# A change to a kernel

A Trainium2 kernel in Tile. Each change is traced through the code before it is run; then its result is given, and at the end why.

## The inputs

From the reference program:

~~~python
D_MODEL = 4096
BATCH = 1
SEQ = 512
DEPTH = 1
N_MIXERS = 2
HEAD_DIM = 64
N_Q_HEADS = D_MODEL // HEAD_DIM
N_KV_HEADS = N_Q_HEADS // 8
GROUP = N_Q_HEADS // N_KV_HEADS
ATTN_INNER = N_Q_HEADS * HEAD_DIM
KV_DIM = N_KV_HEADS * HEAD_DIM
ATTN_IN_COLS = 2 * ATTN_INNER + 2 * KV_DIM
WINDOW = 128
BLOCK = 128
CONV_INNER = D_MODEL
CONV_WIDTH = 31
CONV_IN_COLS = 3 * CONV_INNER
N_ATTN_LAYERS = (DEPTH + N_MIXERS - 1) // N_MIXERS
N_CONV_LAYERS = DEPTH // N_MIXERS
EPS = 1e-5
kernel_name = "hybrid_swa_sink_conformer_conv"
_drawn_inputs = setup_inputs
def setup_inputs(seed: int = 0) -> dict:
    key = jax.random.key(seed)
    ks = jax.random.split(key, 18)
    nrm = jax.random.normal
    NA, NC = N_ATTN_LAYERS, N_CONV_LAYERS
    return {
        "x": nrm(ks[0], (BATCH, SEQ, D_MODEL), jnp.float32),
        "norm_g": 1.0 + 0.01 * nrm(ks[1], (DEPTH, D_MODEL), jnp.float32),
        "attn_w_in": nrm(ks[2], (NA, D_MODEL, ATTN_IN_COLS), jnp.float32) * D_MODEL ** -0.5,
        "attn_b_in": 0.01 * nrm(ks[3], (NA, ATTN_IN_COLS), jnp.float32),
        "attn_sinks": 0.5 * nrm(ks[4], (NA, N_Q_HEADS), jnp.float32),
        "attn_w_out": nrm(ks[5], (NA, ATTN_INNER, D_MODEL), jnp.float32) * ATTN_INNER ** -0.5,
        "attn_b_out": 0.01 * nrm(ks[6], (NA, D_MODEL), jnp.float32),
        "conv_w_in": nrm(ks[7], (NC, D_MODEL, CONV_IN_COLS), jnp.float32) * D_MODEL ** -0.5,
        "conv_b_in": 0.01 * nrm(ks[8], (NC, CONV_IN_COLS), jnp.float32),
        "conv_dw_w": nrm(ks[9], (NC, CONV_WIDTH, CONV_INNER), jnp.float32) * CONV_WIDTH ** -0.5,
        "conv_dw_b": 0.01 * nrm(ks[10], (NC, CONV_INNER), jnp.float32),
        "conv_ln_g": 1.0 + 0.01 * nrm(ks[11], (NC, CONV_INNER), jnp.float32),
        "conv_ln_b": 0.01 * nrm(ks[12], (NC, CONV_INNER), jnp.float32),
        "conv_w_out": nrm(ks[13], (NC, CONV_INNER, D_MODEL), jnp.float32) * CONV_INNER ** -0.5,
        "conv_b_out": 0.01 * nrm(ks[14], (NC, D_MODEL), jnp.float32),
        "final_g": 1.0 + 0.01 * nrm(ks[15], (D_MODEL,), jnp.float32),
    }
def setup_inputs(seed=0):
    import zlib
    import numpy as np
    out = dict(_drawn_inputs(seed))
    spreads = {}
    factors = {'norm_g': 8.0,
     'attn_b_in': 8.0,
     'attn_sinks': 64.0,
     'attn_b_out': 200.0,
     'final_g': 180.856}
    for name, (base, spread) in spreads.items():
        noise = np.random.default_rng([zlib.crc32(name.encode()), seed]).standard_normal(out[name].shape)
        drawn = base * np.exp(spread * noise) if base else spread * noise
        out[name] = __import__('jax').numpy.asarray(drawn.astype(out[name].dtype))
    for name, factor in factors.items():
        out[name] = (out[name] * factor).astype(out[name].dtype)
    return out
~~~

## The kernel

This version passes the check below.

~~~python
from contextlib import ExitStack
import concourse.bass as bass
import concourse.tile as tile
from concourse import mybir
from concourse.masks import make_identity
from concourse._compat import with_exitstack
F32 = mybir.dt.float32
F32R = mybir.dt.float32r
I32 = mybir.dt.int32
AF = mybir.ActivationFunctionType
ALU = mybir.AluOpType
AX = mybir.AxisListType
P = 128
D = 4096
S = 512
HD = 64
NH = 64
NG = 8
KT = D // P
NB = S // P
KC = 4
NC = KT // KC
TPG = 9
NT = NG * TPG
CW = 512
NCC = D // CW
EPS = 1e-5
SCALE = HD ** -0.5
BIG = -3.0e38
RAW = 5
WB = 4
@with_exitstack
def hybrid_block_kernel(
    ctx: ExitStack,
    tc: tile.TileContext,
    x: bass.AP,
    xT: bass.AP,
    norm_g: bass.AP,
    w_in: bass.AP,
    b_in: bass.AP,
    sinks: bass.AP,
    w_out: bass.AP,
    b_out: bass.AP,
    final_g: bass.AP,
    out: bass.AP,
):
    nc = tc.nc
    PS = bass.MemoryType.PSUM
    const = ctx.enter_context(tc.tile_pool(name="const", bufs=1))
    ps_m = ctx.enter_context(tc.tile_pool(name="ps_m", bufs=4, space=PS))
    wpool = ctx.enter_context(tc.tile_pool(name="wpool", bufs=1))
    xg = ctx.enter_context(tc.tile_pool(name="xg", bufs=1))
    small = ctx.enter_context(tc.tile_pool(name="small", bufs=1))
    dram = ctx.enter_context(tc.tile_pool(name="dram", bufs=1, space=bass.MemoryType.DRAM))
    ident = const.tile([P, P], F32, name="ident")
    make_identity(nc, ident)
    mask = const.tile([P, 2, P], F32, name="mask")
    nc.gpsimd.memset(mask, 1.0)
    nc.gpsimd.affine_select(
        out=mask, in_=mask, pattern=[[0, 2], [-1, P]], compare_op=ALU.is_ge,
        fill=0.0, base=0, channel_multiplier=1,
    )
    ones = const.tile([P, P], F32, name="ones")
    nc.vector.memset(ones, 1.0)
    gcol = const.tile([P, KT], F32, name="gcol")
    nc.gpsimd.dma_start(gcol, norm_g)
    bcol = const.tile([P, NT], F32, name="bcol")
    nc.gpsimd.dma_start(bcol, b_in)
    sink = const.tile([P, NH], F32, name="sink")
    nc.gpsimd.dma_start(sink, sinks.broadcast_to([P, NH]))
    nsink = const.tile([P, NH], F32, name="nsink")
    nc.vector.tensor_scalar_mul(nsink, sink, -1.0)
    rbc = const.tile([P, S], F32, name="rbc")
    def mm(*a, **k):
        tc.keep_in_program_order(nc.tensor.matmul(*a, **k))
    def tr(*a, **k):
        tc.keep_in_program_order(nc.tensor.transpose(*a, **k))
    clock = [0, 0]
    due = []
    def at(slot, fn):
        due.append((slot, len(due), fn))
    def tick():
        clock[0] += 1
        for item in sorted(d for d in due if d[0] <= clock[0]):
            due.remove(item)
            item[2]()
    gT = dram.tile([KT, P, S], F32, name="gT")
    def split(src, hi, lo):
        nc.scalar.copy(hi, src)
        nc.vector.tensor_tensor(lo, src, hi.bitcast(F32), op=ALU.subtract)
    def rsqrt(v, y, n):
        a = small.tile([P, n], F32, name="rs_a", tag="rs_a", bufs=2)
        nc.scalar.activation(a, v, AF.Sqrt)
        nc.vector.reciprocal(y, a)
        nc.vector.tensor_tensor(a, y, y, op=ALU.mult)
        nc.vector.tensor_tensor(a, a, v, op=ALU.mult)
        nc.vector.tensor_scalar(a, a, -0.5, 1.5, op0=ALU.mult, op1=ALU.add)
        nc.vector.tensor_tensor(y, y, a, op=ALU.mult)
    def load_w(src):
        raw = wpool.tile([P, CW], F32, name="raw", tag="raw", bufs=RAW)
        nc.sync.dma_start(raw, src)
        hi = wpool.tile([P, CW], F32R, name="whi", tag="whi", bufs=WB)
        lo = wpool.tile([P, CW], F32R, name="wlo", tag="wlo", bufs=WB)
        split(raw, hi, lo)
        return hi, lo
    HS = S // 2
    KG = 8
    gs = {}
    yacc = [None, None]
    def load_g(half, kc):
        gh = xg.tile([P, KG, HS], F32R, name=f"gh{half}_{kc}", tag="hi", bufs=8)
        gl = xg.tile([P, KG, HS], F32R, name=f"gl{half}_{kc}", tag="lo", bufs=8)
        gs[half, kc] = gh, gl
        for j in range(0, KG, 2):
            raw = wpool.tile([P, 2, HS], F32, name="graw", tag="raw", bufs=RAW)
            kt = kc * KG + j
            nc.sync.dma_start(
                raw, gT[kt:kt + 2, :, half * HS:(half + 1) * HS].rearrange("k p s -> p k s")
            )
            split(raw, gh[:, j:j + 2, :], gl[:, j:j + 2, :])
    def mm_out(half, cc):
        for tb in range(2):
            yacc[tb] = ps_m.tile([P, CW], F32, name="acc")
        for kt in range(KT):
            if kt == 18 and (half, cc) == (0, 0):
                load_g(0, 3)
            if kt == 8 and half == 0 and 2 <= cc < 6:
                load_g(1, cc - 2)
            wh, wl = load_w(w_out[cc, kt])
            for tb in range(2):
                ts = slice(tb * P, (tb + 1) * P)
                h, l = (t[:, kt % KG, ts] for t in gs[half, kt // KG])
                mm(yacc[tb], h, wh, start=(kt == 0), stop=False)
                mm(yacc[tb], h, wl, start=False, stop=False)
                mm(yacc[tb], l, wh, start=False, stop=(kt == KT - 1))
            if kt % 2:
                tick()
    with ExitStack() as ph:
        att = ph.enter_context(tc.tile_pool(name="att", bufs=1))
        ps_s = ph.enter_context(tc.tile_pool(name="ps_s", bufs=2, space=PS))
        ps_t = ph.enter_context(tc.tile_pool(name="ps_t", bufs=1, space=PS))
        ps_o = ph.enter_context(tc.tile_pool(name="ps_o", bufs=1, space=PS))
        xh = [None] * NC
        xl = [None] * NC
        def load_x(kc):
            xh[kc] = xg.tile([P, KC, S], F32R, name=f"xh{kc}", tag="hi", bufs=8)
            xl[kc] = xg.tile([P, KC, S], F32R, name=f"xl{kc}", tag="lo", bufs=8)
            for j in range(KC):
                kt = kc * KC + j
                raw = wpool.tile([P, S], F32, name="xraw", tag="raw", bufs=RAW)
                nc.sync.dma_start(raw, xT[kt])
                nc.scalar.activation(xh[kc][:, j, :], raw, AF.Copy, scale=gcol[:, kt:kt + 1])
                nc.vector.scalar_tensor_tensor(
                    xl[kc][:, j, :], raw, gcol[:, kt:kt + 1], xh[kc][:, j, :].bitcast(F32),
                    op0=ALU.mult, op1=ALU.subtract,
                )
        def mm_chunk(acc, t, kc):
            wh, wl = load_w(w_in[t, kc])
            for j in range(KC):
                h, l = wh[:, j * P:(j + 1) * P], wl[:, j * P:(j + 1) * P]
                xhj, xlj = xh[kc][:, j, :], xl[kc][:, j, :]
                mm(acc, h, xhj, start=(kc == 0 and j == 0), stop=False)
                mm(acc, h, xlj, start=False, stop=False)
                mm(acc, l, xhj, start=False, stop=(kc == NC - 1 and j == KC - 1))
        def scaled(acc, tag="tmp"):
            t = att.tile([P, S], F32, name=tag, tag=tag, bufs=2)
            nc.vector.tensor_tensor(t, acc, rbc, op=ALU.mult)
            return t
        def norm_row():
            W = 512
            ssq = small.tile([P, NB, D // W], F32, name="ssq")
            for b in range(NB):
                for c in range(D // W):
                    xr = att.tile([P, W], F32, name="xr", tag="tmp", bufs=2)
                    nc.gpsimd.dma_start(xr, x[b * P:(b + 1) * P, c * W:(c + 1) * W])
                    nc.scalar.activation(xr, xr, AF.Square, accum_out=ssq[:, b, c:c + 1])
            v = small.tile([P, NB], F32, name="v4")
            nc.vector.tensor_reduce(v, ssq, axis=AX.X, op=ALU.add)
            nc.vector.tensor_scalar(v, v, 1.0 / D, EPS, op0=ALU.mult, op1=ALU.add)
            r = small.tile([P, NB], F32, name="r4")
            rsqrt(v, r, NB)
            pr = ps_t.tile([P, S], F32, name="pr", tag="pt")
            for b in range(NB):
                rb = small.tile([P, P], F32, name="rb", tag="rb", bufs=2)
                nc.vector.tensor_scalar_mul(rb, ones, r[:, b:b + 1])
                mm(pr[:, b * P:(b + 1) * P], rb, ident, start=True, stop=True)
            nc.vector.tensor_copy(rbc, pr)
        def kv_tile(g, acc):
            t = g * TPG
            b = bcol[:, t:t + 1]
            tmp = scaled(acc)
            kh = att.tile([P, S], F32R, name="kh", tag="kh", bufs=1)
            kl = att.tile([P, S], F32R, name="kl", tag="kl", bufs=1)
            nc.scalar.activation(kh[0:HD], tmp[0:HD], AF.Identity, bias=b[0:HD])
            nc.vector.scalar_tensor_tensor(
                kl[0:HD], tmp[0:HD], b[0:HD], kh[0:HD].bitcast(F32), op0=ALU.add, op1=ALU.subtract
            )
            nc.scalar.copy(kh[HD:P], kh[0:HD].bitcast(F32))
            nc.vector.tensor_copy(kl[HD:P], kl[0:HD].bitcast(F32))
            vT = att.tile([P, S], F32, name="vT", tag="tmp", bufs=2)
            nc.scalar.activation(vT[HD:P], tmp[HD:P], AF.Identity, bias=b[HD:P])
            vv = att.tile([P, NB, 2, HD], F32R, name="vv", tag="vv", bufs=2)
            def values():
                pv = ps_t.tile([P, NB, HD], F32, name="pv", tag="pt")
                for n in range(NB):
                    tr(pv[:, n, :], vT[HD:P, n * P:(n + 1) * P], ident[HD:P, HD:P])
                nc.scalar.copy(vv[:, :, 0, :], pv)
                nc.vector.tensor_tensor(
                    vv[:, :, 1, :], pv, vv[:, :, 0, :].bitcast(F32), op=ALU.subtract
                )
            at(clock[0] + 2, values)
            return kh, kl, vv
        def q_tile(g, p, acc):
            t = g * TPG + 1 + 2 * p
            b = bcol[:, t:t + 1]
            tmp = scaled(acc)
            q2 = att.tile([P, 2, S], F32R, name="q2", tag="q2", bufs=2)
            lo, hi = slice(0, HD), slice(HD, P)
            for h, own, other in ((0, lo, hi), (1, hi, lo)):
                nc.scalar.activation(q2[own, h, :], tmp[own], AF.Identity, bias=b[own])
                nc.vector.scalar_tensor_tensor(
                    q2[other, h, :], tmp[own], b[own], q2[own, h, :].bitcast(F32),
                    op0=ALU.add, op1=ALU.subtract,
                )
            return q2
        def scores(g, p, n, q2, kh, kl):
            hh = g * NG + 2 * p
            ps = ps_s.tile([P, 2, 2, P], F32, name="ps")
            for h in range(2):
                qb = q2[:, h, n * P:(n + 1) * P]
                o = ps[:, h, :, :] if n else ps[:, h, 1, :]
                ks = slice((n - 1) * P, (n + 1) * P) if n else slice(0, P)
                mm(o, qb, kh[:, ks], start=True, stop=False)
                mm(o, qb, kl[:, ks], start=False, stop=True)
            sm = ps[:, :, 0, :]
            if n == 0:
                nc.vector.memset(sm, BIG)
            nc.vector.copy_predicated(sm, mask.bitcast(I32), ps[:, :, 1, :])
            nm = small.tile([P, 2], F32, name="nm", tag="nm", bufs=3)
            nc.vector.tensor_reduce(nm, sm, axis=AX.X, op=ALU.max, negate=True)
            nc.vector.scalar_tensor_tensor(
                nm, nm, SCALE, nsink[:, hh:hh + 2], op0=ALU.mult, op1=ALU.min
            )
            es = small.tile([P, 2], F32, name="es", tag="es", bufs=3)
            nc.vector.tensor_tensor(es, nm, sink[:, hh:hh + 2], op=ALU.add)
            pr = att.tile([P, 2, P], F32, name="prob", tag="prob", bufs=3)
            den = small.tile([P, 2], F32, name="den", tag="den", bufs=3)
            for h in range(2):
                nc.scalar.activation(
                    pr[:, h, :], ps[:, h, 0, :], AF.Exp, bias=nm[:, h:h + 1], scale=SCALE,
                    accum_out=den[:, h:h + 1],
                )
            nc.scalar.activation(es, es, AF.Exp)
            nc.vector.tensor_tensor(den, den, es, op=ALU.add)
            nc.vector.reciprocal(den, den)
            for h in range(2):
                nc.vector.tensor_scalar_mul(pr[:, h, :], pr[:, h, :], den[:, h:h + 1])
            return pr
        def turn(n, pr):
            pt = ps_t.tile([P, 2, P], F32, name="pt", tag="pt")
            for h in range(2):
                tr(pt[:, h, :], pr[:, h, :], ident)
            ph_ = att.tile([P, 2, P], F32R, name="ph", tag="ph", bufs=2)
            pl_ = att.tile([P, 2, P], F32, name="pl", tag="pl", bufs=2)
            nc.scalar.copy(ph_, pt)
            nc.vector.tensor_tensor(pl_, pt, ph_.bitcast(F32), op=ALU.subtract)
            parts = []
            for cur in ((True, False) if n else (True,)):
                for src in (ph_.bitcast(F32), pl_):
                    w = att.tile([P, 2, P], F32R, name="pw", tag="pw", bufs=8)
                    nc.gpsimd.affine_select(
                        out=w, in_=src, fill=0.0,
                        pattern=[[0, 2], [1 if cur else -1, P]],
                        compare_op=ALU.is_ge if cur else ALU.is_gt,
                        base=0, channel_multiplier=-1 if cur else 1,
                    )
                    parts.append((n if cur else n - 1, w))
            return parts
        def attend(po, parts, vv):
            for i, (blk, w) in enumerate(parts):
                mm(po, vv[:, blk, :, :], w, start=(i == 0), stop=(i == len(parts) - 1))
        LAG, STEP = 2, 3
        def pair(g, p, q2, kh, kl, vv, then):
            o = att.tile([P, S], F32, name="o", tag="o", bufs=2)
            lo, hi = slice(0, HD), slice(HD, P)
            po = [None]
            def first(n):
                pr = scores(g, p, n, q2, kh, kl)
                at(clock[0] + LAG, lambda: second(n, pr))
            def second(n, pr):
                parts = turn(n, pr)
                at(clock[0] + LAG, lambda: third(n, parts))
            def third(n, parts):
                if n % 2 == 0:
                    po[0] = ps_o.tile([P, 2, 2, P], F32, name="po")
                attend(po[0][:, n % 2], parts, vv)
                if n % 2 == 0:
                    return
                ov = o.rearrange("p (m n q) -> p m n q", m=NB // 2, q=P)[:, n // 2]
                for h, own, other in ((0, lo, hi), (1, hi, lo)):
                    ot = att.tile([P, 2, P], F32, name="ot", tag="ot", bufs=2)
                    nc.scalar.copy(ot[own], po[0][other, :, h, :])
                    nc.vector.tensor_tensor(ov[own], po[0][own, :, h, :], ot[own], op=ALU.add)
                if n == NB - 1:
                    then(o)
            for n in range(NB):
                clock[1] = max(clock[1] + STEP, clock[0] + LAG)
                at(clock[1], lambda n=n: first(n))
        def gate(g, p, acc):
            t = g * TPG + 2 + 2 * p
            z = scaled(acc, "z")
            nc.scalar.activation(z, z, AF.Silu, bias=bcol[:, t:t + 1])
            return z
        def finish(g, p, o, z):
            nc.vector.tensor_tensor(o, o, z, op=ALU.mult)
            nc.gpsimd.dma_start(gT[g * 4 + p], o)
        class Group:
            pass
        def evacuate(t, acc):
            g, i = divmod(t, TPG)
            if i == 0:
                st.kv = kv_tile(g, acc)
                return
            p = (i - 1) // 2
            have = st.have.setdefault(t - (i - 1) % 2, {})
            def both(**k):
                have.update(k)
                if len(have) == 2:
                    finish(g, p, have["o"], have["z"])
            if i % 2:
                pair(g, p, q_tile(g, p, acc), *st.kv, lambda o: both(o=o))
            else:
                both(z=gate(g, p, acc))
        st = Group()
        st.have = {}
        NPRE = 4
        accs = [ps_m.tile([P, S], F32, name="acc") for _ in range(NPRE)]
        for kc in range(NC):
            load_x(kc)
            for t in range(NPRE):
                mm_chunk(accs[t], t, kc)
        norm_row()
        for t in range(NPRE):
            evacuate(t, accs[t])
        for t in range(NPRE, NT):
            acc = ps_m.tile([P, S], F32, name="acc")
            for kc in range(NC):
                mm_chunk(acc, t, kc)
                if t == NT - 1 and 0 < kc < 4:
                    load_g(0, kc - 1)
                tick()
            evacuate(t, acc)
        mm_out(0, 0)
        while due:
            tick()
    outp = ctx.enter_context(tc.tile_pool(name="outp", bufs=1))
    for half in range(2):
        ys = [outp.tile([P, D], F32, name=f"y{tb}", tag="y", bufs=2) for tb in range(2)]
        ssq = [small.tile([P, NCC], F32, name=f"sq{tb}", tag="sq", bufs=4) for tb in range(2)]
        for cc in range(NCC):
            cs = slice(cc * CW, (cc + 1) * CW)
            bo = outp.tile([P, CW], F32, name="bo", tag="bo", bufs=2)
            nc.gpsimd.dma_start(bo, b_out[:, cs].broadcast_to([P, CW]))
            fg = outp.tile([P, CW], F32, name="fg", tag="fg", bufs=2)
            nc.gpsimd.dma_start(fg, final_g[:, cs].broadcast_to([P, CW]))
            xbs = []
            for tb in range(2):
                r0 = half * HS + tb * P
                xb = outp.tile([P, CW], F32, name="xb", tag="xb", bufs=3)
                nc.gpsimd.dma_start(xb, x[r0:r0 + P, cs])
                nc.gpsimd.tensor_tensor(xb, xb, bo, op=ALU.add)
                xbs.append(xb)
            if (half, cc) != (0, 0):
                mm_out(half, cc)
            for tb in range(2):
                y = ys[tb][:, cs]
                nc.vector.tensor_tensor(xbs[tb], yacc[tb], xbs[tb], op=ALU.add)
                nc.vector.tensor_tensor(y, xbs[tb], fg, op=ALU.mult)
                nc.scalar.activation(
                    xbs[tb], xbs[tb], AF.Square, accum_out=ssq[tb][:, cc:cc + 1]
                )
        for tb in range(2):
            r0 = half * HS + tb * P
            v = small.tile([P, 1], F32, name="v1", tag="v1", bufs=2)
            nc.vector.tensor_reduce(v, ssq[tb], axis=AX.X, op=ALU.add)
            nc.vector.tensor_scalar(v, v, 1.0 / D, EPS, op0=ALU.mult, op1=ALU.add)
            r = small.tile([P, 1], F32, name="r1", tag="r1", bufs=2)
            rsqrt(v, r, 1)
            for c in range(4):
                cs = slice(c * (D // 4), (c + 1) * (D // 4))
                if c % 2:
                    nc.scalar.mul(ys[tb][:, cs], ys[tb][:, cs], r)
                else:
                    nc.vector.tensor_scalar_mul(ys[tb][:, cs], ys[tb][:, cs], r)
                nc.sync.dma_start(out[r0:r0 + P, cs], ys[tb][:, cs])
def _columns():
    cols = []
    for g in range(NG):
        cols += range(D + g * HD, D + (g + 1) * HD)
        cols += range(D + NG * HD + g * HD, D + NG * HD + (g + 1) * HD)
        for p in range(4):
            c = g * 512 + p * P
            cols += range(c, c + P)
            cols += range(D + 2 * NG * HD + c, D + 2 * NG * HD + c + P)
    return cols
def kernel(x, norm_g, attn_w_in, attn_b_in, attn_sinks, attn_w_out, attn_b_out, final_g, **_):
    import numpy as np
    import concourse.bacc as bacc
    from concourse.bass_utils import run_bass_kernel_spmd
    cols = _columns()
    x2 = np.ascontiguousarray(x[0])
    w = np.asarray(attn_w_in)[0][:, cols]
    arrays = {
        "x": x2,
        "xT": np.ascontiguousarray(x2.T).reshape(KT, P, S),
        "norm_g": np.ascontiguousarray(np.asarray(norm_g)[0].reshape(KT, P).T),
        "w_in": np.ascontiguousarray(
            w.reshape(NC, KC, P, NT, P).transpose(3, 0, 2, 1, 4)
        ).reshape(NT, NC, P, KC * P),
        "b_in": np.ascontiguousarray(np.asarray(attn_b_in)[0][cols].reshape(NT, P).T),
        "sinks": np.ascontiguousarray(np.asarray(attn_sinks)[0])[None],
        "w_out": np.ascontiguousarray(
            np.asarray(attn_w_out)[0].reshape(KT, P, NCC, CW).transpose(2, 0, 1, 3)
        ),
        "b_out": np.ascontiguousarray(np.asarray(attn_b_out)[0])[None],
        "final_g": np.ascontiguousarray(final_g)[None],
    }
    nc = bacc.Bacc("TRN2", target_bir_lowering=False, num_devices=1)
    args = [
        nc.dram_tensor(f"in_{k}", a.shape, mybir.dt.from_np(a.dtype), kind="ExternalInput").ap()
        for k, a in arrays.items()
    ]
    y = nc.dram_tensor("out_y", (S, D), F32, kind="ExternalOutput").ap()
    with tile.TileContext(nc, schedule_with_timeline_sim=True) as tc:
        hybrid_block_kernel(tc, *args, y)
    r = run_bass_kernel_spmd(nc, [{f"in_{k}": a for k, a in arrays.items()}], core_ids=[0])
    return r.results[0]["out_y"].reshape(1, S, D)
~~~

## The check

Each version is built for the chip and then run in the instruction-level simulator with its race detector on. The run must end, and the outputs must be finite and agree with the reference within bounds. A version can fail by a data race, a semaphore race, a deadlock, NaN or inf, wrong values, a read of memory that it has not written, or a refusal by the build. The simulator fills memory that was never written with NaN and refuses most reads of bytes that still belong to an earlier tile. Tile gives a tile its slot at its first write; tiles of one tag take their slots in the order in which the code first writes them, while other ready work may be reordered; a deadlock over slots is found when the kernel is built.

## Change 1, to the kernel above

~~~diff
--- before.py
+++ after.py
@@ -22,13 +22,16 @@
 NC = KT // KC
 TPG = 9
 NT = NG * TPG
+QH = P // 2
+TILES = ("kv", "q0", "q1", "z0", "q2", "z1", "q3", "z2", "z3")
 CW = 512
 NCC = D // CW
 EPS = 1e-5
 SCALE = HD ** -0.5
 BIG = -3.0e38
-RAW = 5
+RAW = 6
 WB = 4
+HOLD = 16
 @with_exitstack
 def hybrid_block_kernel(
     ctx: ExitStack,
@@ -54,31 +57,40 @@
     dram = ctx.enter_context(tc.tile_pool(name="dram", bufs=1, space=bass.MemoryType.DRAM))
     ident = const.tile([P, P], F32, name="ident")
     make_identity(nc, ident)
-    mask = const.tile([P, 2, P], F32, name="mask")
+    mask = const.tile([P, 2, QH], F32, name="mask")
     nc.gpsimd.memset(mask, 1.0)
-    nc.gpsimd.affine_select(
-        out=mask, in_=mask, pattern=[[0, 2], [-1, P]], compare_op=ALU.is_ge,
-        fill=0.0, base=0, channel_multiplier=1,
-    )
-    ones = const.tile([P, P], F32, name="ones")
-    nc.vector.memset(ones, 1.0)
+    for h in range(2):
+        rows = mask[h * QH:(h + 1) * QH]
+        nc.gpsimd.affine_select(
+            out=rows, in_=rows, pattern=[[0, 2], [-1, QH]], compare_op=ALU.is_ge,
+            fill=0.0, base=0, channel_multiplier=1,
+        )
+    one = const.tile([P, 1], F32, name="one")
+    nc.vector.memset(one, 0.0)
+    nc.scalar.activation(one, one, AF.Exp)
     gcol = const.tile([P, KT], F32, name="gcol")
-    nc.gpsimd.dma_start(gcol, norm_g)
+    nc.sync.dma_start(gcol, norm_g)
     bcol = const.tile([P, NT], F32, name="bcol")
     nc.gpsimd.dma_start(bcol, b_in)
-    sink = const.tile([P, NH], F32, name="sink")
-    nc.gpsimd.dma_start(sink, sinks.broadcast_to([P, NH]))
-    nsink = const.tile([P, NH], F32, name="nsink")
+    sink = const.tile([P, NH // 2], F32, name="sink")
+    for h in range(2):
+        nc.gpsimd.dma_start(
+            sink[h * QH:(h + 1) * QH], sinks[h:h + 1].broadcast_to([QH, NH // 2])
+        )
+    nsink = const.tile([P, NH // 2], F32, name="nsink")
     nc.vector.tensor_scalar_mul(nsink, sink, -1.0)
+    nbcol = const.tile([P, NT], F32, name="nbcol")
+    nc.vector.tensor_scalar_mul(nbcol, bcol, -1.0)
     rbc = const.tile([P, S], F32, name="rbc")
     def mm(*a, **k):
         tc.keep_in_program_order(nc.tensor.matmul(*a, **k))
     def tr(*a, **k):
         tc.keep_in_program_order(nc.tensor.transpose(*a, **k))
-    clock = [0, 0]
+    clock = [0, 0, 0]
     due = []
     def at(slot, fn):
-        due.append((slot, len(due), fn))
+        clock[2] += 1
+        due.append((slot, clock[2], fn))
     def tick():
         clock[0] += 1
         for item in sorted(d for d in due if d[0] <= clock[0]):
@@ -106,35 +118,35 @@
     HS = S // 2
     KG = 8
     gs = {}
-    yacc = [None, None]
-    def load_g(half, kc):
-        gh = xg.tile([P, KG, HS], F32R, name=f"gh{half}_{kc}", tag="hi", bufs=8)
-        gl = xg.tile([P, KG, HS], F32R, name=f"gl{half}_{kc}", tag="lo", bufs=8)
-        gs[half, kc] = gh, gl
-        for j in range(0, KG, 2):
-            raw = wpool.tile([P, 2, HS], F32, name="graw", tag="raw", bufs=RAW)
-            kt = kc * KG + j
-            nc.sync.dma_start(
-                raw, gT[kt:kt + 2, :, half * HS:(half + 1) * HS].rearrange("k p s -> p k s")
+    def load_g(half, i):
+        kc, j = divmod(2 * i, KG)
+        if j == 0:
+            gs[half, kc] = (
+                xg.tile([P, KG, HS], F32R, name=f"gh{half}_{kc}", tag="hi", bufs=8),
+                xg.tile([P, KG, HS], F32R, name=f"gl{half}_{kc}", tag="lo", bufs=8),
             )
-            split(raw, gh[:, j:j + 2, :], gl[:, j:j + 2, :])
-    def mm_out(half, cc):
-        for tb in range(2):
-            yacc[tb] = ps_m.tile([P, CW], F32, name="acc")
+        gh, gl = gs[half, kc]
+        raw = wpool.tile([P, 2, HS], F32, name="graw", tag="raw", bufs=RAW)
+        kt = 2 * i
+        nc.sync.dma_start(
+            raw, gT[kt:kt + 2, :, half * HS:(half + 1) * HS].rearrange("k p s -> p k s")
+        )
+        split(raw, gh[:, j:j + 2, :], gl[:, j:j + 2, :])
+    def mm_out(half, cc, beside=None):
+        acc = [ps_m.tile([P, CW], F32, name="acc") for _ in range(2)]
         for kt in range(KT):
-            if kt == 18 and (half, cc) == (0, 0):
-                load_g(0, 3)
-            if kt == 8 and half == 0 and 2 <= cc < 6:
-                load_g(1, cc - 2)
+            for fn in (beside or {}).get(kt, ()):
+                fn()
             wh, wl = load_w(w_out[cc, kt])
             for tb in range(2):
-                ts = slice(tb * P, (tb + 1) * P)
-                h, l = (t[:, kt % KG, ts] for t in gs[half, kt // KG])
-                mm(yacc[tb], h, wh, start=(kt == 0), stop=False)
-                mm(yacc[tb], h, wl, start=False, stop=False)
-                mm(yacc[tb], l, wh, start=False, stop=(kt == KT - 1))
-            if kt % 2:
-                tick()
+                mm_block(acc[tb], half, kt, tb, wh, wl)
+        return acc
+    def mm_block(acc, half, kt, tb, wh, wl):
+        ts = slice(tb * P, (tb + 1) * P)
+        h, l = (t[:, kt % KG, ts] for t in gs[half, kt // KG])
+        mm(acc, h, wh, start=(kt == 0), stop=False)
+        mm(acc, h, wl, start=False, stop=False)
+        mm(acc, l, wh, start=False, stop=(kt == KT - 1))
     with ExitStack() as ph:
         att = ph.enter_context(tc.tile_pool(name="att", bufs=1))
         ps_s = ph.enter_context(tc.tile_pool(name="ps_s", bufs=2, space=PS))
@@ -166,14 +178,13 @@
             t = att.tile([P, S], F32, name=tag, tag=tag, bufs=2)
             nc.vector.tensor_tensor(t, acc, rbc, op=ALU.mult)
             return t
+        ssq = small.tile([P, NB, NC], F32, name="ssq")
+        def squares(b, c):
+            W = D // NC
+            xr = att.tile([P, W], F32, name="xr", tag="tmp", bufs=2)
+            nc.gpsimd.dma_start(xr, x[b * P:(b + 1) * P, c * W:(c + 1) * W])
+            nc.scalar.activation(xr, xr, AF.Square, accum_out=ssq[:, b, c:c + 1])
         def norm_row():
-            W = 512
-            ssq = small.tile([P, NB, D // W], F32, name="ssq")
-            for b in range(NB):
-                for c in range(D // W):
-                    xr = att.tile([P, W], F32, name="xr", tag="tmp", bufs=2)
-                    nc.gpsimd.dma_start(xr, x[b * P:(b + 1) * P, c * W:(c + 1) * W])
-                    nc.scalar.activation(xr, xr, AF.Square, accum_out=ssq[:, b, c:c + 1])
             v = small.tile([P, NB], F32, name="v4")
             nc.vector.tensor_reduce(v, ssq, axis=AX.X, op=ALU.add)
             nc.vector.tensor_scalar(v, v, 1.0 / D, EPS, op0=ALU.mult, op1=ALU.add)
@@ -181,10 +192,11 @@
             rsqrt(v, r, NB)
             pr = ps_t.tile([P, S], F32, name="pr", tag="pt")
             for b in range(NB):
-                rb = small.tile([P, P], F32, name="rb", tag="rb", bufs=2)
-                nc.vector.tensor_scalar_mul(rb, ones, r[:, b:b + 1])
+                rb = att.tile([P, 2, P], F32, name="rb", tag="prob", bufs=3)[:, 0]
+                nc.vector.tensor_copy(rb, r[:, b:b + 1].to_broadcast([P, P]))
                 mm(pr[:, b * P:(b + 1) * P], rb, ident, start=True, stop=True)
             nc.vector.tensor_copy(rbc, pr)
+        NW = S // QH + 1
         def kv_tile(g, acc):
             t = g * TPG
             b = bcol[:, t:t + 1]
@@ -197,93 +209,108 @@
             )
             nc.scalar.copy(kh[HD:P], kh[0:HD].bitcast(F32))
             nc.vector.tensor_copy(kl[HD:P], kl[0:HD].bitcast(F32))
-            vT = att.tile([P, S], F32, name="vT", tag="tmp", bufs=2)
-            nc.scalar.activation(vT[HD:P], tmp[HD:P], AF.Identity, bias=b[HD:P])
-            vv = att.tile([P, NB, 2, HD], F32R, name="vv", tag="vv", bufs=2)
-            def values():
-                pv = ps_t.tile([P, NB, HD], F32, name="pv", tag="pt")
-                for n in range(NB):
-                    tr(pv[:, n, :], vT[HD:P, n * P:(n + 1) * P], ident[HD:P, HD:P])
-                nc.scalar.copy(vv[:, :, 0, :], pv)
-                nc.vector.tensor_tensor(
-                    vv[:, :, 1, :], pv, vv[:, :, 0, :].bitcast(F32), op=ALU.subtract
-                )
-            at(clock[0] + 2, values)
-            return kh, kl, vv
+            vT = att.tile([P, QH + S + QH], F32, name="vT", tag="vT", bufs=1)
+            nc.gpsimd.memset(vT[HD:P, 0:QH], 0.0)
+            nc.gpsimd.memset(vT[HD:P, QH + S:], 0.0)
+            nc.scalar.activation(vT[HD:P, QH:QH + S], tmp[HD:P], AF.Identity, bias=b[HD:P])
+            vv = att.tile([P, NW, 2, HD], F32R, name="vv", tag="vv", bufs=1)
+            vw = att.tile([P, NW - 1, 2, HD], F32R, name="vw", tag="vw", bufs=1)
+            def values(m0, m1):
+                pv = ps_t.tile([P, m1 - m0, HD], F32, name="pv", tag="pt")
+                for m in range(m0, m1):
+                    tr(pv[:, m - m0, :], vT[HD:P, m * QH:m * QH + P], ident[HD:P, HD:P])
+                hi, lo = (vv[:, m0:m1, i, :] for i in range(2))
+                nc.scalar.copy(hi, pv)
+                nc.vector.tensor_tensor(lo, pv, hi.bitcast(F32), op=ALU.subtract)
+            def twice():
+                nc.gpsimd.tensor_copy(vw[0:QH], vv[0:QH, 1:].bitcast(F32))
+                nc.gpsimd.tensor_copy(vw[QH:P], vv[QH:P, :NW - 1].bitcast(F32))
+            at(clock[0] + 1, lambda: values(0, 5))
+            at(clock[0] + 2, lambda: (values(5, NW), twice()))
+            return kh, kl, vv, vw
         def q_tile(g, p, acc):
-            t = g * TPG + 1 + 2 * p
+            t = g * TPG + TILES.index(f"q{p}")
             b = bcol[:, t:t + 1]
             tmp = scaled(acc)
-            q2 = att.tile([P, 2, S], F32R, name="q2", tag="q2", bufs=2)
+            q2 = att.tile([P, S // QH, 2, QH], F32R, name="q2", tag="q2", bufs=2)
+            tv = tmp.rearrange("p (u q) -> p u q", q=QH)
             lo, hi = slice(0, HD), slice(HD, P)
             for h, own, other in ((0, lo, hi), (1, hi, lo)):
-                nc.scalar.activation(q2[own, h, :], tmp[own], AF.Identity, bias=b[own])
+                nc.scalar.activation(q2[own, :, h, :], tv[own], AF.Identity, bias=b[own])
                 nc.vector.scalar_tensor_tensor(
-                    q2[other, h, :], tmp[own], b[own], q2[own, h, :].bitcast(F32),
+                    q2[other, :, h, :], tv[own], b[own], q2[own, :, h, :].bitcast(F32),
                     op0=ALU.add, op1=ALU.subtract,
                 )
             return q2
         def scores(g, p, n, q2, kh, kl):
-            hh = g * NG + 2 * p
-            ps = ps_s.tile([P, 2, 2, P], F32, name="ps")
-            for h in range(2):
-                qb = q2[:, h, n * P:(n + 1) * P]
-                o = ps[:, h, :, :] if n else ps[:, h, 1, :]
-                ks = slice((n - 1) * P, (n + 1) * P) if n else slice(0, P)
-                mm(o, qb, kh[:, ks], start=True, stop=False)
-                mm(o, qb, kl[:, ks], start=False, stop=True)
-            sm = ps[:, :, 0, :]
+            hh = slice(g * 4 + p, g * 4 + p + 1)
+            ps = ps_s.tile([P, 2, QH + P], F32, name="ps")
+            for u in range(2):
+                t0 = n * P + u * QH
+                k0 = max(t0 - P, 0)
+                o = ps[:, u, k0 - (t0 - P):]
+                qb = q2[:, 2 * n + u]
+                mm(o, qb, kh[:, k0:t0 + QH], start=True, stop=False)
+                mm(o, qb, kl[:, k0:t0 + QH], start=False, stop=True)
             if n == 0:
-                nc.vector.memset(sm, BIG)
-            nc.vector.copy_predicated(sm, mask.bitcast(I32), ps[:, :, 1, :])
+                for u in range(2):
+                    nc.vector.memset(ps[:, u, 0:P - u * QH], BIG)
+            nc.vector.copy_predicated(ps[:, :, 0:QH], mask.bitcast(I32), ps[:, :, P:])
             nm = small.tile([P, 2], F32, name="nm", tag="nm", bufs=3)
-            nc.vector.tensor_reduce(nm, sm, axis=AX.X, op=ALU.max, negate=True)
-            nc.vector.scalar_tensor_tensor(
-                nm, nm, SCALE, nsink[:, hh:hh + 2], op0=ALU.mult, op1=ALU.min
+            nc.vector.tensor_reduce(nm, ps[:, :, 0:P], axis=AX.X, op=ALU.max, negate=True)
+            nc.vector.tensor_scalar(
+                nm, nm, SCALE, nsink[:, hh], op0=ALU.mult, op1=ALU.min
             )
             es = small.tile([P, 2], F32, name="es", tag="es", bufs=3)
-            nc.vector.tensor_tensor(es, nm, sink[:, hh:hh + 2], op=ALU.add)
             pr = att.tile([P, 2, P], F32, name="prob", tag="prob", bufs=3)
             den = small.tile([P, 2], F32, name="den", tag="den", bufs=3)
-            for h in range(2):
+            for u in range(2):
                 nc.scalar.activation(
-                    pr[:, h, :], ps[:, h, 0, :], AF.Exp, bias=nm[:, h:h + 1], scale=SCALE,
-                    accum_out=den[:, h:h + 1],
+                    pr[:, u, :], ps[:, u, 0:P], AF.Exp, bias=nm[:, u:u + 1], scale=SCALE,
+                    accum_out=den[:, u:u + 1],
                 )
-            nc.scalar.activation(es, es, AF.Exp)
+            nc.scalar.activation(es, nm, AF.Exp, bias=sink[:, hh])
             nc.vector.tensor_tensor(den, den, es, op=ALU.add)
             nc.vector.reciprocal(den, den)
-            for h in range(2):
-                nc.vector.tensor_scalar_mul(pr[:, h, :], pr[:, h, :], den[:, h:h + 1])
+            for u in range(2):
+                nc.vector.tensor_scalar_mul(pr[:, u, :], pr[:, u, :], den[:, u:u + 1])
             return pr
         def turn(n, pr):
             pt = ps_t.tile([P, 2, P], F32, name="pt", tag="pt")
-            for h in range(2):
-                tr(pt[:, h, :], pr[:, h, :], ident)
-            ph_ = att.tile([P, 2, P], F32R, name="ph", tag="ph", bufs=2)
-            pl_ = att.tile([P, 2, P], F32, name="pl", tag="pl", bufs=2)
-            nc.scalar.copy(ph_, pt)
-            nc.vector.tensor_tensor(pl_, pt, ph_.bitcast(F32), op=ALU.subtract)
-            parts = []
-            for cur in ((True, False) if n else (True,)):
-                for src in (ph_.bitcast(F32), pl_):
-                    w = att.tile([P, 2, P], F32R, name="pw", tag="pw", bufs=8)
-                    nc.gpsimd.affine_select(
-                        out=w, in_=src, fill=0.0,
-                        pattern=[[0, 2], [1 if cur else -1, P]],
-                        compare_op=ALU.is_ge if cur else ALU.is_gt,
-                        base=0, channel_multiplier=-1 if cur else 1,
-                    )
-                    parts.append((n if cur else n - 1, w))
-            return parts
-        def attend(po, parts, vv):
-            for i, (blk, w) in enumerate(parts):
-                mm(po, vv[:, blk, :, :], w, start=(i == 0), stop=(i == len(parts) - 1))
+            for u in range(2):
+                tr(pt[:, u, :], pr[:, u, :], ident)
+            wh = att.tile([P, 2, P], F32R, name="wh", tag="wh", bufs=2)
+            wl = att.tile([P, 2, P], F32R, name="wl", tag="wl", bufs=2)
+            ww = att.tile([P, 2, P], F32R, name="ww", tag="ww", bufs=2)
+            lo, hi = slice(0, QH), slice(QH, P)
+            nc.scalar.copy(wh, pt)
+            nc.vector.tensor_tensor(wl, pt, wh.bitcast(F32), op=ALU.subtract)
+            def keep(out, src, own):
+                nc.gpsimd.affine_select(
+                    out=out, in_=src.bitcast(F32), fill=0.0,
+                    pattern=[[0, 4], [1 if own else -1, QH]],
+                    compare_op=ALU.is_ge if own else ALU.is_gt,
+                    base=0, channel_multiplier=-1 if own else 1,
+                )
+            keep(ww[lo], wh[lo], True)
+            keep(ww[hi], wl[lo], True)
+            if n:
+                keep(wh[lo], wh[lo], False)
+                keep(wl[lo], wl[lo], False)
+            return wh, wl, ww
+        def attend(po, n, parts, vv, vw):
+            wh, wl, ww = parts
+            for u in range(2):
+                m = 2 * n + u
+                o = po[:, u]
+                if m:
+                    mm(o, vv[:, m - 1, :, :], wh[:, u], start=True, stop=False)
+                    mm(o, vv[:, m - 1, :, :], wl[:, u], start=False, stop=False)
+                mm(o, vw[:, m, :, :], ww[:, u], start=(m == 0), stop=True)
         LAG, STEP = 2, 3
-        def pair(g, p, q2, kh, kl, vv, then):
-            o = att.tile([P, S], F32, name="o", tag="o", bufs=2)
+        def pair(g, p, q2, kh, kl, vv, vw, then):
             lo, hi = slice(0, HD), slice(HD, P)
-            po = [None]
+            po, o = [None], [None]
             def first(n):
                 pr = scores(g, p, n, q2, kh, kl)
                 at(clock[0] + LAG, lambda: second(n, pr))
@@ -293,73 +320,103 @@
             def third(n, parts):
                 if n % 2 == 0:
                     po[0] = ps_o.tile([P, 2, 2, P], F32, name="po")
-                attend(po[0][:, n % 2], parts, vv)
+                attend(po[0][:, n % 2], n, parts, vv, vw)
                 if n % 2 == 0:
                     return
-                ov = o.rearrange("p (m n q) -> p m n q", m=NB // 2, q=P)[:, n // 2]
+                if n == 1:
+                    o[0] = att.tile([P, S], F32, name="o", tag="o", bufs=2)
+                ov = o[0].rearrange("p (m u q) -> p m u q", m=NB // 2, q=QH)[:, n // 2]
+                pq = po[0].rearrange("p n u (h q) -> p (n u) h q", h=2)
                 for h, own, other in ((0, lo, hi), (1, hi, lo)):
-                    ot = att.tile([P, 2, P], F32, name="ot", tag="ot", bufs=2)
-                    nc.scalar.copy(ot[own], po[0][other, :, h, :])
-                    nc.vector.tensor_tensor(ov[own], po[0][own, :, h, :], ot[own], op=ALU.add)
+                    ot = att.tile([P, 4, QH], F32, name="ot", tag="ot", bufs=2)
+                    nc.scalar.copy(ot[own], pq[other, :, h, :])
+                    nc.vector.tensor_tensor(ov[own], pq[own, :, h, :], ot[own], op=ALU.add)
                 if n == NB - 1:
-                    then(o)
+                    then(o[0])
             for n in range(NB):
-                clock[1] = max(clock[1] + STEP, clock[0] + LAG)
+                clock[1] = max(clock[1] + (STEP if g else LAG), clock[0] + LAG)
                 at(clock[1], lambda n=n: first(n))
         def gate(g, p, acc):
-            t = g * TPG + 2 + 2 * p
+            t = g * TPG + TILES.index(f"z{p}")
             z = scaled(acc, "z")
-            nc.scalar.activation(z, z, AF.Silu, bias=bcol[:, t:t + 1])
+            e = att.tile([P, S], F32, name="e", tag="tmp", bufs=2)
+            nc.scalar.activation(e, z, AF.Exp, scale=-1.0, bias=nbcol[:, t:t + 1])
+            nc.gpsimd.tensor_scalar_add(z, z, bcol[:, t:t + 1])
+            nc.vector.tensor_scalar_add(e, e, one)
+            nc.vector.reciprocal(e, e)
+            nc.gpsimd.tensor_tensor(z, z, e, op=ALU.mult)
             return z
         def finish(g, p, o, z):
             nc.vector.tensor_tensor(o, o, z, op=ALU.mult)
             nc.gpsimd.dma_start(gT[g * 4 + p], o)
-        class Group:
-            pass
+        kv = [None]
+        have = {}
+        def both(g, p, **k):
+            got = have.setdefault((g, p), {})
+            got.update(k)
+            if len(got) == 2:
+                finish(g, p, got["o"], got["z"])
         def evacuate(t, acc):
             g, i = divmod(t, TPG)
-            if i == 0:
-                st.kv = kv_tile(g, acc)
+            if TILES[i] == "kv":
+                kv[0] = kv_tile(g, acc)
                 return
-            p = (i - 1) // 2
-            have = st.have.setdefault(t - (i - 1) % 2, {})
-            def both(**k):
-                have.update(k)
-                if len(have) == 2:
-                    finish(g, p, have["o"], have["z"])
-            if i % 2:
-                pair(g, p, q_tile(g, p, acc), *st.kv, lambda o: both(o=o))
+            p = int(TILES[i][1])
+            if TILES[i][0] == "q":
+                pair(g, p, q_tile(g, p, acc), *kv[0], lambda o: both(g, p, o=o))
             else:
-                both(z=gate(g, p, acc))
-        st = Group()
-        st.have = {}
+                both(g, p, z=gate(g, p, acc))
         NPRE = 4
         accs = [ps_m.tile([P, S], F32, name="acc") for _ in range(NPRE)]
+        rows = [(b, c) for b in range(NB) for c in range(NC)]
         for kc in range(NC):
             load_x(kc)
+            if kc == NC - 1:
+                norm_row()
             for t in range(NPRE):
                 mm_chunk(accs[t], t, kc)
-        norm_row()
-        for t in range(NPRE):
-            evacuate(t, accs[t])
+                if kc == NC - 1:
+                    evacuate(t, accs[t])
+                elif kc:
+                    for _ in range(2):
+                        if rows:
+                            squares(*rows.pop(0))
         for t in range(NPRE, NT):
             acc = ps_m.tile([P, S], F32, name="acc")
             for kc in range(NC):
                 mm_chunk(acc, t, kc)
-                if t == NT - 1 and 0 < kc < 4:
-                    load_g(0, kc - 1)
+                if t == NT - 1 and kc:
+                    load_g(0, 2 * kc - 2)
+                    load_g(0, 2 * kc - 1)
                 tick()
             evacuate(t, acc)
-        mm_out(0, 0)
         while due:
             tick()
     outp = ctx.enter_context(tc.tile_pool(name="outp", bufs=1))
+    def scale_out(half, tb, y, sq, pieces):
+        r0 = half * HS + tb * P
+        r = small.tile([P, 1], F32, name="r1", tag="r1", bufs=2)
+        def root():
+            v = small.tile([P, 1], F32, name="v1", tag="v1", bufs=2)
+            nc.vector.tensor_reduce(v, sq, axis=AX.X, op=ALU.add)
+            nc.vector.tensor_scalar(v, v, 1.0 / D, EPS, op0=ALU.mult, op1=ALU.add)
+            rsqrt(v, r, 1)
+        def piece(i):
+            w = D // pieces
+            c = slice(i * w, (i + 1) * w)
+            if i % 3 == 1:
+                nc.scalar.mul(y[:, c], y[:, c], r)
+            else:
+                nc.vector.tensor_scalar_mul(y[:, c], y[:, c], r)
+            nc.sync.dma_start(out[r0:r0 + P, c], y[:, c])
+        return [root] + [lambda i=i: piece(i) for i in range(pieces)]
+    later = []
     for half in range(2):
         ys = [outp.tile([P, D], F32, name=f"y{tb}", tag="y", bufs=2) for tb in range(2)]
-        ssq = [small.tile([P, NCC], F32, name=f"sq{tb}", tag="sq", bufs=4) for tb in range(2)]
-        for cc in range(NCC):
+        sq = [small.tile([P, NCC], F32, name=f"sq{tb}", tag="sq", bufs=4) for tb in range(2)]
+        def bring(cc):
             cs = slice(cc * CW, (cc + 1) * CW)
-            bo = outp.tile([P, CW], F32, name="bo", tag="bo", bufs=2)
+            bo = outp.tile([P, CW], F32, name="bo", tag="bo", bufs=1)
             nc.gpsimd.dma_start(bo, b_out[:, cs].broadcast_to([P, CW]))
             fg = outp.tile([P, CW], F32, name="fg", tag="fg", bufs=2)
             nc.gpsimd.dma_start(fg, final_g[:, cs].broadcast_to([P, CW]))
@@ -370,38 +427,68 @@
                 nc.gpsimd.dma_start(xb, x[r0:r0 + P, cs])
                 nc.gpsimd.tensor_tensor(xb, xb, bo, op=ALU.add)
                 xbs.append(xb)
-            if (half, cc) != (0, 0):
-                mm_out(half, cc)
+            return fg, xbs
+        def land(tb, cc, acc, fg, xb):
+            y = ys[tb][:, cc * CW:(cc + 1) * CW]
+            nc.vector.tensor_tensor(xb, acc, xb, op=ALU.add)
+            nc.scalar.activation(y, xb, AF.Square, accum_out=sq[tb][:, cc:cc + 1])
+            nc.vector.tensor_tensor(y, xb, fg, op=ALU.mult)
+        last = half == 1
+        for cc in range(NCC - last):
+            fg, xbs = bring(cc)
+            beside = {}
+            if half == 0 and cc == 0:
+                beside = {4: [lambda: load_g(0, 14)], 14: [lambda: load_g(0, 15)]}
+            elif half == 0:
+                for j, kt in enumerate((3, 13, 23)):
+                    i = 3 * (cc - 1) + j
+                    if i < KT // 2:
+                        beside[kt] = [lambda i=i: load_g(1, i)]
+            elif cc == 0:
+                beside = {1 + 3 * i: [fn] for i, fn in enumerate(later)}
+            elif cc == NCC - 2:
+                held = {}
+                def hold(kt):
+                    i, j = divmod(kt - HOLD, 4)
+                    if j == 0:
+                        held[i] = (
+                            xg.tile([P, 4, CW], F32R, name=f"wh{i}", tag="hi", bufs=8),
+                            xg.tile([P, 4, CW], F32R, name=f"wl{i}", tag="lo", bufs=8),
+                        )
+                    raw = wpool.tile([P, CW], F32, name="raw", tag="raw", bufs=RAW)
+                    nc.sync.dma_start(raw, w_out[NCC - 1, kt])
+                    split(raw, *(w[:, j, :] for w in held[i]))
+                beside = {2 * i: [lambda kt=HOLD + i: hold(kt)] for i in range(KT - HOLD)}
+            acc = mm_out(half, cc, beside)
             for tb in range(2):
-                y = ys[tb][:, cs]
-                nc.vector.tensor_tensor(xbs[tb], yacc[tb], xbs[tb], op=ALU.add)
-                nc.vector.tensor_tensor(y, xbs[tb], fg, op=ALU.mult)
-                nc.scalar.activation(
-                    xbs[tb], xbs[tb], AF.Square, accum_out=ssq[tb][:, cc:cc + 1]
-                )
+                land(tb, cc, acc[tb], fg, xbs[tb])
+        if not last:
+            for tb in range(2):
+                fns = scale_out(half, tb, ys[tb], sq[tb], 4)
+                later += fns
+            continue
+        fg, xbs = bring(NCC - 1)
+        acc = [ps_m.tile([P, CW], F32, name="acc") for _ in range(2)]
+        for kt in range(HOLD):
+            wh, wl = load_w(w_out[NCC - 1, kt])
+            for tb in range(2):
+                mm_block(acc[tb], half, kt, tb, wh, wl)
         for tb in range(2):
-            r0 = half * HS + tb * P
-            v = small.tile([P, 1], F32, name="v1", tag="v1", bufs=2)
-            nc.vector.tensor_reduce(v, ssq[tb], axis=AX.X, op=ALU.add)
-            nc.vector.tensor_scalar(v, v, 1.0 / D, EPS, op0=ALU.mult, op1=ALU.add)
-            r = small.tile([P, 1], F32, name="r1", tag="r1", bufs=2)
-            rsqrt(v, r, 1)
-            for c in range(4):
-                cs = slice(c * (D // 4), (c + 1) * (D // 4))
-                if c % 2:
-                    nc.scalar.mul(ys[tb][:, cs], ys[tb][:, cs], r)
-                else:
-                    nc.vector.tensor_scalar_mul(ys[tb][:, cs], ys[tb][:, cs], r)
-                nc.sync.dma_start(out[r0:r0 + P, cs], ys[tb][:, cs])
+            for kt in range(HOLD, KT):
+                i, j = divmod(kt - HOLD, 4)
+                wh, wl = (w[:, j, :] for w in held[i])
+                mm_block(acc[tb], half, kt, tb, wh, wl)
+            land(tb, NCC - 1, acc[tb], fg, xbs[tb])
+            for fn in scale_out(half, tb, ys[tb], sq[tb], 8):
+                fn()
 def _columns():
     cols = []
     for g in range(NG):
         cols += range(D + g * HD, D + (g + 1) * HD)
         cols += range(D + NG * HD + g * HD, D + NG * HD + (g + 1) * HD)
-        for p in range(4):
-            c = g * 512 + p * P
+        for name in TILES[1:]:
+            c = g * 512 + int(name[1]) * P + (D + 2 * NG * HD if name[0] == "z" else 0)
             cols += range(c, c + P)
-            cols += range(D + 2 * NG * HD + c, D + 2 * NG * HD + c + P)
     return cols
 def kernel(x, norm_g, attn_w_in, attn_b_in, attn_sinks, attn_w_out, attn_b_out, final_g, **_):
     import numpy as np
@@ -418,7 +505,7 @@
             w.reshape(NC, KC, P, NT, P).transpose(3, 0, 2, 1, 4)
         ).reshape(NT, NC, P, KC * P),
         "b_in": np.ascontiguousarray(np.asarray(attn_b_in)[0][cols].reshape(NT, P).T),
-        "sinks": np.ascontiguousarray(np.asarray(attn_sinks)[0])[None],
+        "sinks": np.ascontiguousarray(np.asarray(attn_sinks)[0].reshape(NH // 2, 2).T),
         "w_out": np.ascontiguousarray(
             np.asarray(attn_w_out)[0].reshape(KT, P, NCC, CW).transpose(2, 0, 1, 3)
         ),
~~~

### Trace

1. The diff in order.
- Constants: `QH=64`, `TILES`, `RAW` 5 to 6, `HOLD=16`.
- Mask becomes [P,2,64], built in two 64-row halves. `ones` is replaced by `one`. `sink`/`nsink` become [P,32]; `nbcol` is new. `at` uses a counter.
- `load_g` loads by pairs of rows of `gT`. `mm_out` takes `beside` and returns its banks.
- `squares` is interleaved with the first tiles; `norm_row` moves before chunk 7, with `rb` under tag `prob`.
- Values are padded (`vT` 640 columns) into `vv` (9 windows) and `vw` (8), all bufs=1.
- Scores work on 64 queries × 2 heads in rows, [P,2,192] in PSUM. `turn`, `attend` and the output layout follow.
- The gate uses Exp instead of Silu.
- The tail: half 0's scaling is deferred into half 1, and the last column's weights are held in `xg`.

2. Scores for n=0. For u=0, t0=0, k0=0, and `o = ps[:, 0, 128:192]` takes keys 0..63; memset covers 0:128. For u=1, t0=64, `o = ps[:, 1, 64:192]` takes 128 keys; memset covers 0:64. Every column is written. For n=1,u=0, t0=128, k0=0, and all 192 columns are written. The tile is 1536 bytes, one bank. u=1's start clears bits over the bank where u=0's sums sit; the Trainium skill's PSUM page says only bits clear, not data, and u=0's group is already complete.

3. The window. Slot j is key t0-128+j, in window when j>q; slot 128+j is key t0+j, valid when j<=q. The mask keeps q-j>=0 and `copy_predicated(ps[:, :, 0:QH], mask..., ps[:, :, P:])` folds the current keys into the expired slots. Rows are (h,q), matching `q2[:, 2 * n + u]` of shape [P,2,64]. The second half's mask slice starts at partition 64 with base 0, so it needs channels counted from the operand's start. The printed text does not define that; the code uses the same reading in both `mask` and `keep`. This remains a residual risk.

4. Do `vv` and `vw` hold the right keys? `vv[:, m]` row r is key 64m-64+r; m=8 reads `vT` columns 512..639, the end. `attend` uses `vv[:, m-1]`, row r = t0-128+r, which matches the slots. `vw` low rows come from `vv[0:QH, 1:]`: key t0+r. High rows come from `vv[QH:P, :NW-1]`: key t0+r again. `ww` low is the high part, `ww` high the low part of the same current weights. The sum is complete.

5. For n=0 `keep(..., False)` is skipped. Query block m=1 then multiplies unfiltered slots 0..63 by `vv[:, 0]` rows 0..63. These are transposes of `nc.gpsimd.memset(vT[HD:P, 0:QH], 0.0)`, so zero times finite weights. BIG slots give exp of a huge negative, which is 0. m=0 skips `wh`. No error there.

6. Clock and single buffers. Steady group, kv evacuated at T: q0 scores at T+10,13,16,19; q1 at 22..31; q2 (evacuated T+32) 34..43; q3 (T+48) 50..59, last `third` at T+63. The next kv is at T+72, so every read of `kh`, `vv`, `vw` precedes the new write in code. Group 0: q0 at 2..8, q1 at 10..16, q2 at 18..24, q3 at 26..32, last third 36; kv1 comes at 48. The second `values` call and the first scores both fall on slot 2, and the counter puts values first.

7. `o`, `z`, `q2` with two buffers. Group 0's q2 tile is written at clock 8 after `tick` has emitted q0's last score at 8. z0 is held until 12, z1 until 20, z2 is written at 32 and finishes there. o2 lives 24..32 and o3 starts at 32: two live tiles, exactly the slots. Steady: finishes at T+24, 40, 56, 64. There is no waiting circle.

8. `squares`: 32 pairs; kc 1..4 with 4 tiles × 2 pops empties the list before `norm_row` at kc 7. `ssq` is full. `rb` copies r along the free dimension; times identity it gives r[n] in every row, as before. Four tiles under `prob` with three slots are freed by the preceding matmuls.

9. Output layout: `pq` is [p,(n u),h,q], `ov` is [p,u=4,q] at m=n//2. Token = 256m+128(n%2)+64u+q. High and low partitions are added per head as before.

10. Gate: z/(1+exp(-(z)-b)). `norm_g`×8 gives standard deviation near 8, extremes near 45, so exp reaches about 1e19, far below fp32's limit. In-place order: ACT reads z, then Pool adds the bias; a tracked dependency.

11. Space in bytes. Old: const 5024, wpool 26624, xg 131072, att 50176, small about 1024 more than new. New: const 4036, wpool 28672, xg 131072, att: tmp 4096, kh/kl 4096, vT 2560, vv 4608, vw 4096, q2 8192, prob 3072, wh/wl/ww 6144, z 4096, o 4096, ot 2048 = 47104. New total is about 3 KiB below the old total that was accepted. outp = 32768+2048+4096+6144 = 45056, inside att's area. Banks: 4+2+1+1 = 8.

12. `load_g(0, i)` at t=71: i=0..13, rows up to 27 (group 6), written. i=14,15 (rows 28..31, group 7) run in `mm_out(0,0)` at kt 4 and 14, after z3's evacuation and the drained `due`; first use at kt 28 and 30. Slots: gh0_0 at kc=1 follows xh0's last read at kc=0; i=4, 8, 12 at kc 3, 5, 7 follow xh1..3. gh1 uses xh4..7; i=15 falls at cc=6. `held`, four pairs, takes gh0's slots in half 1. Sizes are equal at 8192.

13. `later` holds 10 functions, at kt 1..28 of `mm_out(1,0)`; the new `y` tiles are first written in `land` afterwards, so bufs=2 suffices. `scale_out` takes `half`, `y`, `sq` as arguments, so closures do not drift. `hold` fills kt 16..31 in cc=6; the last column starts at kt=0 and stops at 31.

14. Operand legality: `keep(ww[hi], wl[lo], True)` on Pool reads partitions 0..63 and writes 64..127. The Trainium skill does not say that GpSimd may not do so; it describes cores owning native partitions, so this is the least certain operand. No Pool operand is in PSUM. `tensor_scalar` with an immediate and a [P,1] pointer is one pointer scalar, ordinary for VectorE. Its successor `keep(wl[lo], wl[lo], False)` overwrites what it reads, a hazard between tracked accesses.

15. Weighing: layout, slots, space and order all close. The riskiest new access is step 5's unfiltered weights, closed by the `vT` memset; what stays open is affine_select on shifted partitions. The forecast is a pass.

Verdict before the run: it passes the check (chance of passing: 82 in 100).

### Result

The version passed the check.

## Why change 1 passed

A near version deadlocked:

~~~text
DeadlockException: Deadlock detected!
Tile vT_4624 (needed by I-4625, InstMemset from kernel.py::212) is waiting for a slot of tag 'vT' (without tag= or offset=, a tile's tag is its name) of pool 'att' (bufs=1); all of that tag's slots are held by vT_2543.
Tile vv_2547 (needed by I-2581, InstTensorCopy from kernel.py::222) is waiting for a slot of tag 'vv' (without tag= or offset=, a tile's tag is its name) of pool 'att' (bufs=1); all of that tag's slots are held by vv_913.
Tile pt_2601 (needed by I-2602, InstMatmult from kernel.py::88) is waiting for a slot of tag 'pt' (without tag= or offset=, a tile's tag is its name) of pool 'ps_t' (bufs=1); all of that tag's slots are held by pv_2575.
[cut]
~~~

From that version to this one:

~~~diff
--- before.py
+++ after.py
@@ -87,8 +87,9 @@
     def tr(*a, **k):
         tc.keep_in_program_order(nc.tensor.transpose(*a, **k))
-    clock = [0, 0]
+    clock = [0, 0, 0]
     due = []
     def at(slot, fn):
-        due.append((slot, len(due), fn))
+        clock[2] += 1
+        due.append((slot, clock[2], fn))
     def tick():
         clock[0] += 1
@@ -309,7 +310,6 @@
         LAG, STEP = 2, 3
         def pair(g, p, q2, kh, kl, vv, vw, then):
-            o = att.tile([P, S], F32, name="o", tag="o", bufs=2)
             lo, hi = slice(0, HD), slice(HD, P)
-            po = [None]
+            po, o = [None], [None]
             def first(n):
                 pr = scores(g, p, n, q2, kh, kl)
@@ -324,5 +324,7 @@
                 if n % 2 == 0:
                     return
-                ov = o.rearrange("p (m u q) -> p m u q", m=NB // 2, q=QH)[:, n // 2]
+                if n == 1:
+                    o[0] = att.tile([P, S], F32, name="o", tag="o", bufs=2)
+                ov = o[0].rearrange("p (m u q) -> p m u q", m=NB // 2, q=QH)[:, n // 2]
                 pq = po[0].rearrange("p n u (h q) -> p (n u) h q", h=2)
                 for h, own, other in ((0, lo, hi), (1, hi, lo)):
@@ -331,7 +333,7 @@
                     nc.vector.tensor_tensor(ov[own], pq[own, :, h, :], ot[own], op=ALU.add)
                 if n == NB - 1:
-                    then(o)
+                    then(o[0])
             for n in range(NB):
-                clock[1] = max(clock[1] + STEP, clock[0] + LAG)
+                clock[1] = max(clock[1] + (STEP if g else LAG), clock[0] + LAG)
                 at(clock[1], lambda n=n: first(n))
         def gate(g, p, acc):
~~~

The place most likely to break is group 1's `vv` taking the single slot while group 0 still reads it. The near version scheduled every group with `clock[1] + STEP`, STEP 3. Group 0's scores then fell at 3 to 12, 15 to 24, 27 to 36 and 39 to 48, so q3's last `second` came at 50 and its `third` at 52. The next `kv_tile` runs at clock 48 and `values(0, 5)` at 49.

That is the printed cycle. pv_2575 holds the only `pt` slot, and its copy I-2581 waits for vv_913. By the code, vv_913's last reader is q3's `attend`, which needs the `turn` due at 50, the only one between `values(0, 5)` at 49 and group 1's own. The numbers from pv_2575 to pt_2601 leave room for the rest of `values(0, 5)` and one weight chunk, so pt_2601 is that `turn`'s tile, and it waits behind pv_2575. vT_4624 only waits in consequence, since vT_2543 cannot finish its transposes.

`(STEP if g else LAG)` prevents this: group 0 starts at 2 to 8, 10 to 16, 18 to 24 and 26 to 32, with its last `third` at 36, before 48. In later groups the last `third` is at T+63 and the next kv at T+72. The rule that a tag's slot must be freed before its next first write is the message's own. The counter in `at` and the late `o` tile do not enter this cycle; neither was run alone.

The trace in hindsight. Step 6 decided it: "last third 36; kv1 comes at 48" is right, though it does not quote the `STEP if g else LAG` choice that gives 36.

Step 11 is false. Old "att 50176" recounts to 46080 bytes, so "about 3 KiB below the old total" is wrong: 5024+26624+131072+46080+1024 is 209824, and 4036+28672+131072+47104 is 210884, each plus the same rest of `small`. In these sums, taken with `att` open, the new total is 1060 bytes larger; the build settles that it fits.

Steps 3 and 14 rested on a guess about `affine_select` on shifted partitions. The pass settles it for the simulator; the chip was not run. Step 10's formula leaves the bias out of the numerator: the code computes (z+b)/(1+exp(-z-b)), as that step's last sentence implies.

To carry over. When a tag is cut to bufs=1 and its reads are deferred by a clock, compute the last deferred read of each group, the first one too, and check that it comes before the next group's first write, including through a shared PSUM slot.
